# A change to a kernel

A Trainium2 kernel in Tile. Each change is traced through the code before it is run; then its result is given, and at the end why.

## The inputs

From the reference program:

~~~python
D_MODEL = 1024
BATCH = 1
SEQ = 256
DEPTH = 2
PLE_DIM = 256
D_FF = 2816
D_RNN = D_MODEL
RNN_BLOCKS = 16
RNN_BW = D_RNN // RNN_BLOCKS
CONV_W = 4
RG_C = 8.0
N_HEADS = 8
HEAD_DIM = 128
D_ATTN = N_HEADS * HEAD_DIM
Q_BLOCK = 128
N_IN = 2 * D_RNN + 3 * D_ATTN + N_HEADS + 2 * D_MODEL
EPS = 1e-6
GRID_W = 64
CTX_LEN = 256
CONV_WIDTH = 31
CONV_PAD = (CONV_WIDTH - 1) // 2
N_Q_HEADS = 16
N_KV_HEADS = 4
HEAD_DIM_2 = 64
WINDOW = 128
BLOCK = 128
ROPE_BASE = 10000.0
NORM_EPS = 1e-6
N_MOD = 9
N_CONV_LAYERS = (DEPTH + 1) // 2
N_ATTN_LAYERS = DEPTH // 2
Q_DIM = N_Q_HEADS * HEAD_DIM_2
KV_DIM = N_KV_HEADS * HEAD_DIM_2
_drawn_inputs = setup_inputs
def setup_inputs(seed=0):
    out = dict(first_inputs(seed))
    for name, value in second_inputs(seed + 1).items():
        if name != "x":
            out[name + "_2"] = value
    return out
def setup_inputs(seed=0):
    import zlib
    import numpy as np
    out = dict(_drawn_inputs(seed))
    spreads = {}
    factors = {'merge_b': 8.0,
     'rg_ba': 24.613,
     'rg_bx': 8.0,
     'q_norm': 5.802,
     'k_norm': 6.455,
     'ple_norm': 4.62,
     'ple_b_gate': 8.0,
     'conv_pw1_b_2': 8.0,
     'conv_dw_b_2': 5.441,
     'conv_ln_g_2': 2.688,
     'conv_ln_b_2': 7.131,
     'conv_pw2_b_2': 4.57,
     'attn_sink_2': 8.0}
    for name, (base, spread) in spreads.items():
        noise = np.random.default_rng([zlib.crc32(name.encode()), seed]).standard_normal(out[name].shape)
        drawn = base * np.exp(spread * noise) if base else spread * noise
        out[name] = __import__('jax').numpy.asarray(drawn.astype(out[name].dtype))
    for name, factor in factors.items():
        out[name] = (out[name] * factor).astype(out[name].dtype)
    return out
~~~

## The kernel

This version passes the check below. Parts that the changes do not touch are left out, as marked.

~~~python
import math
from contextlib import ExitStack
import numpy as np
import concourse.bass as bass
from concourse import mybir
from concourse._compat import with_exitstack
F32 = mybir.dt.float32
F32R = mybir.dt.float32r
BF16 = mybir.dt.bfloat16
AF = mybir.ActivationFunctionType
ALU = mybir.AluOpType
AX = mybir.AxisListType
PSUM = bass.MemoryType.PSUM
P = 128
D = 1024
KT = 8
S = 256
FF = 2816
FT = 22
EPS = 1e-6
NEG = -1.0e30
RG_C = 8.0
CONVW = 31
CPAD = 15
NPE = 10
NAD = 0
NAF = 1
ULEN = S + 2 * CPAD
_VSPEC = []
for _l in range(2):
# ... lines 31 to 35 left out
    ]
_VSPEC += [("lam", 16), ("final_norm", 8), ("final_g", 8), ("c", 8), ("c_ctx", 8)]
_VSPEC += [(f"norm_g{_l}", 24) for _l in range(2)] + [(f"ada_b{_l}", 72) for _l in range(2)]
_VSPEC += [("pw1_b", 16), ("dw_w", 248), ("dw_b", 8), ("ln_g", 8), ("ln_b", 8), ("pw2_b", 8), ("sink", 16)]
VOFF = {}
NV = 0
# ... lines 42 to 44 left out
_CSPEC = [("ident", 128), ("tri", 128), ("triT", 128), ("sel", 2), ("oneh", 8), ("rot", 128), ("cos", 256), ("sin", 256)]
COFF = {}
NC_ = 0
# ... lines 48 to 50 left out
def _constants():
    c = np.zeros((P, NC_), np.float32)
    def put(n, a):
        o, w = COFF[n]
        c[: a.shape[0], o : o + w] = a
# ... lines 56 to 59 left out
    d = i % 64
    half = (d // 16) % 2
    partner = np.where(half == 0, i + 16, i - 16)
    rot = np.zeros((P, P), np.float32)
    rot[partner, i] = 1.0
# ... lines 65 to 70 left out
    put("cos", np.cos(ang).astype(np.float32))
    put("sin", (np.sin(ang) * np.where(half == 0, -1.0, 1.0)[:, None]).astype(np.float32))
    sel = np.zeros((P, 2), np.float32)
    sel[0::32, 0] = 1.0
# ... lines 75 to 81 left out
def _lay_ffin(w):
    return w.reshape(KT, P, 2, FT, P).transpose(3, 1, 2, 0, 4).reshape(FT, P, 2 * KT * P)
def _lay_ffout(w):
    return w.reshape(2, 11, P, KT, P).transpose(0, 3, 2, 1, 4).reshape(2, KT, P, 11 * P)
def _lay_cols(w, width):
    n = w.shape[1] // width
    return w.reshape(KT, P, n, width).transpose(2, 1, 0, 3).reshape(n, P, KT * width)
def _lay_ws(w):
    n = w.shape[1] // (2 * P)
    return w.reshape(KT, P, n, 2, P).transpose(2, 1, 3, 0, 4).reshape(n, P, 2 * KT * P)
def _col(v):
    return v.reshape(-1, P).T
def layout(inputs):
# ... lines 95 to 100 left out
    def put(n, x):
        o, w = VOFF[n]
        vec[: x.shape[0], o : o + w] = x
# ... lines 104 to 113 left out
    put("lam", _col(a["rg_lambda"].reshape(-1)))
    put("final_norm", _col(a["final_norm"]))
    put("final_g", _col(a["final_g_2"]))
    put("c", _col(a["c_2"][0]))
# ... lines 118 to 127 left out
    for l in range(2):
# ... lines 129 to 138 left out
        out[f"wf{l}"] = _lay_cols(w[:, 5120:5128], 8)[0]
        out[f"ga{l}"] = _lay_ws(w[:, 5128:6152])
        out[f"gb{l}"] = _lay_ws(w[:, 6152:7176])
        rg = np.zeros((2, KT, P, P), np.float32)
# ... lines 143 to 147 left out
        out[f"wrnn{l}"] = _lay_ws(a["w_rnn_out"][l])
        out[f"watt{l}"] = _lay_ws(a["w_attn_out"][l])
        out[f"wo{l}"] = _lay_ws(a["w_o"][l])
        out[f"pg{l}"] = _lay_ws(a["ple_w_gate"][l])
        out[f"pp{l}"] = a["ple_w_proj"][l].reshape(2, P, KT, P).transpose(1, 2, 0, 3).reshape(P, 2048)
        out[f"pT{l}"] = a["p"][l, 0].T.reshape(2, P, S).transpose(1, 0, 2).reshape(P, 2 * S)
        out[f"ada{l}"] = a["ada_w_2"][l].reshape(2, 4, P, 18, 512).transpose(3, 0, 2, 1, 4).reshape(18, 2, P, 2048)
    w = a["conv_pw1_w_2"][0]
    out["pw1"] = w.reshape(KT, P, 2, KT, P).transpose(3, 1, 2, 0, 4).reshape(KT, P, 2048)
    out["pw2"] = _lay_ws(a["conv_pw2_w_2"][0])
    w = a["attn_w_qkv_2"][0]
    heads = [h for t in range(8) for h in (8 * (t // 4) + t % 4, 8 * (t // 4) + 4 + t % 4)]
    wq = w[:, :1024].reshape(1024, 16, 64)[:, heads].reshape(1024, 1024)
    out["aq"] = _lay_ws(wq)
    out["ak"] = _lay_ws(w[:, 1024:1280])
    out["av"] = _lay_cols(w[:, 1280:1536], 256)
    wo = a["attn_w_o_2"][0].reshape(16, 64, 1024)[heads].reshape(1024, 1024)
    out["ao"] = _lay_ws(wo)
    return {k: np.ascontiguousarray(v) for k, v in out.items()}
@with_exitstack
def tile_body(ctx, tc, I, out, stop=None, dbg=None):
    nc = tc.nc
    V, A, G, T = nc.vector, nc.scalar, nc.gpsimd, nc.tensor
    cp = ctx.enter_context(tc.tile_pool(name="cp", bufs=1))
    wp = ctx.enter_context(tc.tile_pool(name="wp", bufs=3))
    big = ctx.enter_context(tc.tile_pool(name="big", bufs=12))
    tp = ctx.enter_context(tc.tile_pool(name="tp", bufs=2))
    sp = ctx.enter_context(tc.tile_pool(name="sp", bufs=4))
    pm = ctx.enter_context(tc.tile_pool(name="pm", bufs=4, space=PSUM))
    pst = ctx.enter_context(tc.tile_pool(name="pst", bufs=4, space=PSUM))
    uid = [0]
    def nm(s):
        uid[0] += 1
        return f"{s}_{uid[0]}"
    X = cp.tile([P, KT, 2 * S], F32, tag="X", name="X")
    vec = cp.tile([P, NV], F32, tag="vec", name="vec")
    nc.sync.dma_start(vec[:, 0:8], I["vec"][:, 0:8])
    for k in range(0, KT, 2):
        nc.sync.dma_start(X[:, k : k + 2, 0:S], I["x0"][:, k : k + 2, :])
    def vc(n, j=0, w=1):
        return vec[:, VOFF[n][0] + j : VOFF[n][0] + j + w]
    ones = cp.tile([P, P], F32, tag="ones", name="ones")
    V.memset(ones, 1.0)
    mhalf = cp.tile([P, 8], F32, tag="mhalf", name="mhalf")
    V.memset(mhalf, -0.5)
    ident = cp.tile([P, P], F32, tag="ident", name="ident")
    sel = cp.tile([P, 2], F32, tag="sel", name="sel")
    identb = cp.tile([P, P], BF16, tag="identb", name="identb")
    tri = cp.tile([P, P], BF16, tag="trib", name="trib")
    triT = cp.tile([P, P], BF16, tag="triTb", name="triTb")
    oneh = cp.tile([40, 8], F32R, tag="onehr", name="onehr")
    def constants():
        nc.sync.dma_start(vec[:, 8:], I["vec"][:, 8:])
        t = bigt([P, NC_])
        nc.sync.dma_start(t, I["cst"])
        c = lambda n: t[:, COFF[n][0] : COFF[n][0] + COFF[n][1]]
        V.tensor_copy(ident, c("ident"))
        V.tensor_copy(sel, c("sel"))
        V.tensor_copy(identb, c("ident"))
        V.tensor_copy(tri, c("tri"))
        V.tensor_copy(triT, c("triT"))
        V.tensor_copy(oneh, c("oneh")[:40])
    def load(src, E=2048):
        raw = wp.tile([P, 2048], F32, tag="wraw", name=nm("wraw"), bufs=2)
        hi = wp.tile([P, 2048], F32R, tag="whi", name=nm("whi"))
        lo = wp.tile([P, 2048], F32R, tag="wlo", name=nm("wlo"))
        nc.sync.dma_start(raw[:, :E], src)
        A.copy(hi[:, :E], raw[:, :E])
        V.tensor_sub(lo[:, :E], raw[:, :E], hi[:, :E])
        return hi, lo
    def mm3(o, wh, wl, xh, xl, start, stop):
        T.matmul(o, wh, xh, start=start, stop=False)
        T.matmul(o, wh, xl, start=False, stop=False)
        T.matmul(o, wl, xh, start=False, stop=stop)
    def ps(tag="mm"):
        pool = {"mm": pm, "st": pst}[tag]
        return pool.tile([P, 512], F32, tag=tag, name=nm("ps" + tag))
    def tmp(w=S, tag=None, dt=F32):
        if tag is None:
            return tp.tile([P, w], dt, tag=f"t{w}", name=nm("tmp"), bufs=5)
        return tp.tile([P, w], dt, tag=tag, name=nm("tmp"))
    def sm(w=2):
        return sp.tile([P, 8], F32, tag="sm", name=nm("sm"))[:, :w]
    def bigt(shape, dt=F32):
        n = 1
        for s_ in shape[1:]:
            n *= s_
        t = big.tile([P, 2048], dt, tag="big", name=nm("big"))[:, :n]
        if len(shape) == 3:
            t = t.rearrange("p (a b) -> p a b", a=shape[1])
        elif len(shape) == 4:
            t = t.rearrange("p (a b c) -> p a b c", a=shape[1], b=shape[2])
        return t
    class Sq:
        def __init__(self):
            self.n = 0
        def add(self, src):
            if self.n == 0:
                self.acc = tmp(S, "acc")
                G.tensor_tensor(out=self.acc, in0=src, in1=src, op=ALU.mult)
            else:
                q = tmp()
                G.tensor_tensor(out=q, in0=src, in1=src, op=ALU.mult)
                G.tensor_tensor(out=self.acc, in0=self.acc, in1=q, op=ALU.add)
            self.n += 1
    def rs_cols(acc, inv, eps):
        p_ = ps("st")
        for m in range(2):
            T.matmul(p_[:, m : m + 1], acc[:, m * P : (m + 1) * P], ones[:, 0:1], start=True, stop=True)
        v = sm()
        V.tensor_scalar(v, p_[:, 0:2], inv, eps, ALU.mult, ALU.add)
        r = sm()
        G.tensor_tensor(out=r, in0=v, in1=mhalf[:, 0:2], op=ALU.pow)
        return r
    def bcast(r):
        p_ = ps("st")
        for m in range(2):
            dg = tmp(P, "dg")
            V.tensor_scalar(dg, ident, r[:, m : m + 1], None, ALU.mult)
            T.matmul(p_[:, m * P : (m + 1) * P], ones, dg, start=True, stop=True)
        R = tmp(S, "R")
        A.copy(R, p_[:, 0:S])
        return R
    def stt(o, a, s, b, op0, op1):
        V.scalar_tensor_tensor(o, a, s, b, op0, op1)
    def split(hi, lo, src):
        A.copy(hi, src)
        V.tensor_sub(lo, src, hi)
    class Pre:
        def __init__(self, gain):
            self.gain = gain
            self.h = None
        def add(self, n):
            if self.h is None:
                self.h = bigt([P, KT, S], F32R)
                self.l = bigt([P, KT, S], F32R)
                self.sq = Sq()
            x = X[:, n, 0:S]
            g = vc(self.gain, n)
            A.activation(self.h[:, n, :], x, AF.Copy, scale=g)
            stt(self.l[:, n, :], x, g, self.h[:, n, :], ALU.mult, ALU.subtract)
            self.sq.add(x)
        def done(self):
            self.r = rs_cols(self.sq.acc, 1.0 / D, EPS)
            self.R = bcast(self.r)
            self.Rb = self.R[:, None, :].to_broadcast([P, 2, S])
    def v2(ap):
        return ap.rearrange("p (a b) -> p a b", a=2)
    def gemm_pair(W, hh, hl, k_last=False):
        wh, wl = W
        b = ps()
        ks = [(j, k) for j in range(2) for k in range(KT - 1)] + [(j, KT - 1) for j in range(2)]
        for j, k in ks:
            o = (j * KT + k) * P
            mm3(b[:, j * S : (j + 1) * S], wh[:, o : o + P], wl[:, o : o + P], hh[:, k, :], hl[:, k, :], j == 0 and k == 0, j == 1 and k == KT - 1)
        return b
    def ffn1st(pre, fi, fo, after, fill=True):
        pre.done()
        ah = [bigt([P, 8, S], F32R) for _ in range(3)]
        al = [bigt([P, 8, S], F32R) for _ in range(3)]
        for f in range(FT):
            b = gemm_pair(load(I[fi][f]), pre.h, pre.l)
            t = tmp(512)
            V.tensor_tensor(out=v2(t), in0=v2(b), in1=pre.Rb, op=ALU.mult)
            sg = tmp()
            A.activation(sg, t[:, 0:S], AF.Silu)
# ... lines 314 to 328 left out
    def softplus_table():
        c2 = cp.tile([P, 16], F32, tag="c2", name="c2")
        lam = vc("lam", 0, 16)
        w = [cp.tile([P, 16], F32, tag=f"spw{i}", name=f"spw{i}") for i in range(4)]
        ab, t, d, e = w
        stt(ab, lam, -1.0, lam, ALU.mult, ALU.max)
        A.activation(t, ab, AF.Tanh, scale=1.0 / 32)
# ... lines 336 to 338 left out
        V.tensor_tensor(out=e, in0=e, in1=d, op=ALU.mult)
# ... lines 340 to 343 left out
        V.tensor_tensor(out=e, in0=e, in1=d, op=ALU.mult)
        atanh2(c2, e, t, d)
        V.tensor_scalar(d, lam, -1.0, 0.0, ALU.mult, ALU.max)
        V.tensor_tensor(out=c2, in0=c2, in1=d, op=ALU.add)
        V.tensor_scalar(c2, c2, 2.0, None, ALU.mult)
        m2 = cp.tile([P, 16], F32, tag="m2", name="m2")
        V.tensor_scalar(m2, c2, -2.0, None, ALU.mult)
        return c2, m2
    def atanh2(o, w, z, h):
        V.tensor_tensor(out=z, in0=w, in1=w, op=ALU.mult)
        V.tensor_scalar(h, z, 2.0 / 15, None, ALU.mult)
        for c in (13, 11, 9, 7, 5, 3):
            stt(h, h, 2.0 / c, z, ALU.add, ALU.mult)
        stt(o, h, 2.0, w, ALU.add, ALU.mult)
    def mix(l, pre, after):
        pre.done()
        hh, hl, R, Rb, r = pre.h, pre.l, pre.R, pre.Rb, pre.r
        iv = sm()
        V.tensor_tensor(out=iv, in0=r, in1=r, op=ALU.mult)
        V.reciprocal(iv, iv)
        em = sp.tile([P, 2], F32, tag="em", name=nm("em"), bufs=1)
        V.tensor_scalar(em, iv, EPS, None, ALU.mult)
        rk = sp.tile([P, 2], F32, tag="rk", name=nm("rk"), bufs=1)
        V.tensor_copy(rk, r)
        fr = tp.tile([P, 64], F32, tag="fr", name=nm("fr"), bufs=1)
        nc.sync.dma_start(fr, I[f"wf{l}"])
        fh = tp.tile([P, 64], F32R, tag="fh", name=nm("fh"), bufs=1)
        fl = tp.tile([P, 64], F32R, tag="fl", name=nm("fl"), bufs=1)
        split(fh, fl, fr)
        pf = ps("st")
# ... lines 374 to 376 left out
        V.tensor_tensor(out=f1, in0=pf[:8, 0:S], in1=R[:8], op=ALU.mult)
        V.tensor_scalar(f1, f1, vec[:8, VOFF[f"f_b{l}"][0] : VOFF[f"f_b{l}"][0] + 1], None, ALU.add)
        stt(f2, f1, -1.0, f1, ALU.mult, ALU.max)
        A.activation(f2, f2, AF.Tanh, scale=0.5)
# ... lines 381 to 383 left out
        V.tensor_tensor(out=f2, in0=f2, in1=f3, op=ALU.mult)
        atanh2(f2, f2, f3, f4)
        V.tensor_scalar(f1, f1, 0.0, None, ALU.min)
        V.tensor_tensor(out=f2, in0=f2, in1=f1, op=ALU.subtract)
        V.tensor_tensor_scan(f1, ones[:8, 0:1].to_broadcast([8, S]), f2, 0.0, ALU.mult, ALU.add)
        dc = tp.tile([40, S], F32R, tag="dc", name=nm("dc"), bufs=1)
        V.tensor_scalar(dc, ones[:40, 0:1].to_broadcast([40, S]), 0.0, None, ALU.mult)
        A.copy(dc[0:8], f1)
        V.tensor_tensor(out=f3, in0=f1, in1=dc[0:8], op=ALU.subtract)
# ... lines 393 to 398 left out
        at = bigt([P, KT, S])
        hb_a = sp.tile([P, 8], F32, tag="hba", name=nm("hba"), bufs=1)
        hb_x = sp.tile([P, 8], F32, tag="hbx", name=nm("hbx"), bufs=1)
        hmb = sp.tile([P, 16], F32, tag="hmb", name=nm("hmb"), bufs=1)
# ... lines 403 to 410 left out
            b = ps("st")
# ... lines 412 to 425 left out
        def lru_back(n):
            u, t_ = xb[:, n, :], th[:, n, :]
            stt(u, u, -1.0, t_, ALU.mult, ALU.mult)
            V.tensor_tensor_scan(t_, at[:, n, :], u, 0.0, ALU.mult, ALU.add)
# ... lines 430 to 436 left out
        def gemm_tok(W):
            wh, wl = W
            b = ps()
            for m in range(2):
                for k in range(KT):
                    hx, lx = hh[:, k, m * P : (m + 1) * P], hl[:, k, m * P : (m + 1) * P]
                    mm3(b[:, m * S : (m + 1) * S], hx, lx, wh[:, k * S : (k + 1) * S], wl[:, k * S : (k + 1) * S], k == 0, k == KT - 1)
            return b
        def qk(c, dst, gain):
            b = gemm_tok(load(I[f"qkv{l}"][c]))
            ss = sm(4)
# ... lines 448 to 458 left out
            pt = ps("st")
# ... lines 460 to 465 left out
        qg = sp.tile([P, 1], F32, tag="qg", name=nm("qg"), bufs=1)
# ... lines 467 to 473 left out
        for c in range(4, 8):
            qk(c, kT, vc(f"k_norm{l}"))
        for c in range(4):
            qk(c, qT, qg)
# ... lines 478 to 483 left out
        def head(h):
            s = ps("st")
            bc = oneh[:, h : h + 1].to_broadcast([40, P])
            T.matmul(s[:, 0:P], identb, tri, start=True, stop=False)
            T.matmul(s[:, 0:P], qT[:, h, 0:P], kT[:, h, 0:P], start=False, stop=False)
            T.matmul(s[:, 0:P], bc, dc[:, 0:P], start=False, stop=True)
            T.matmul(s[:, P : P + S], qT[:, h, P:S], kT[:, h, :], start=True, stop=False)
            T.matmul(s[:, 2 * P : 3 * P], identb, tri, start=False, stop=False)
            T.matmul(s[:, P : P + S], bc, dc, start=False, stop=True)
            mx = sm()
            V.tensor_reduce(mx[:, 0:1], s[:, 0:P], AX.X, ALU.max, negate=True)
            V.tensor_reduce(mx[:, 1:2], s[:, P : 3 * P], AX.X, ALU.max, negate=True)
            p_ = tmp(512)[:, 0 : 3 * P]
            sm_ = sm()
            A.activation(p_[:, 0:P], s[:, 0:P], AF.Exp, bias=mx[:, 0:1], accum_out=sm_[:, 0:1])
            A.activation(p_[:, P : 3 * P], s[:, P : 3 * P], AF.Exp, bias=mx[:, 1:2], accum_out=sm_[:, 1:2])
            rc = sm()
            V.reciprocal(rc, sm_)
            V.tensor_scalar(p_[:, 0:P], p_[:, 0:P], rc[:, 0:1], None, ALU.mult)
            V.tensor_scalar(p_[:, P : 3 * P], p_[:, P : 3 * P], rc[:, 1:2], None, ALU.mult)
            pt = ps("st")
            for j in range(3):
                T.transpose(pt[:, j * P : (j + 1) * P], p_[:, j * P : (j + 1) * P], ident)
            pT = tmp(512)[:, 0 : 3 * P]
            A.copy(pT, pt[:, 0 : 3 * P])
            o = ps("st")
            v0, v1 = vt[:, 0, h * P : (h + 1) * P], vt[:, 1, h * P : (h + 1) * P]
            T.matmul(o[:, 0:P], v0, pT[:, 0:P], start=True, stop=True)
            T.matmul(o[:, P:S], v0, pT[:, P:S], start=True, stop=False)
            T.matmul(o[:, P:S], v1, pT[:, S : 3 * P], start=False, stop=True)
            A.copy(oh[:, h, :], o[:, 0:S])
            V.tensor_tensor(out=ol[:, h, :], in0=o[:, 0:S], in1=oh[:, h, :], op=ALU.subtract)
        def rgate(c):
            b = gemm_pair(load(I[f"rgate{l}"][c]), hh, hl)
            t = tmp(512)
            V.tensor_tensor(out=v2(t), in0=v2(b), in1=Rb, op=ALU.mult)
            A.activation(t, t, AF.Gelu_apprx_tanh)
            g = ya[:, 2 * c : 2 * c + 2, :].rearrange("p a b -> p (a b)")
            V.tensor_tensor(out=g, in0=g, in1=t, op=ALU.mult)
            split(yh[:, 2 * c : 2 * c + 2, :].rearrange("p a b -> p (a b)"), yl[:, 2 * c : 2 * c + 2, :].rearrange("p a b -> p (a b)"), g)
        tg = [bigt([P, KT, S]), bigt([P, KT, S])]
        def mgate(i, c):
            b = gemm_pair(load(I[("ga", "gb")[i] + str(l)][c]), hh, hl)
            t = tmp(512)
            V.tensor_tensor(out=v2(t), in0=v2(b), in1=Rb, op=ALU.mult)
            for j in range(2):
                n = 2 * c + j
                A.activation(tg[i][:, n, :], t[:, j * S : (j + 1) * S], AF.Tanh, bias=hmb[:, i * 8 + n : i * 8 + n + 1], scale=0.5)
        for c in range(4):
            head(2 * c)
# ... lines 534 to 540 left out
        for c in range(4):
            b = gemm_pair(load(I[f"watt{l}"][c]), oh, ol)
            g = tg[1][:, 2 * c : 2 * c + 2, :].rearrange("p a b -> p (a b)")
            stt(g, g, 1.0, b, ALU.add, ALU.mult)
        mh = bigt([P, KT, S], F32R)
        ml = bigt([P, KT, S], F32R)
        for c in range(4):
            b = gemm_pair(load(I[f"wrnn{l}"][c]), yh, yl)
            g0 = tg[0][:, 2 * c : 2 * c + 2, :].rearrange("p a b -> p (a b)")
            g1 = tg[1][:, 2 * c : 2 * c + 2, :].rearrange("p a b -> p (a b)")
            stt(g0, g0, 1.0, b, ALU.add, ALU.mult)
            V.tensor_tensor(out=g0, in0=g0, in1=g1, op=ALU.add)
            split(mh[:, 2 * c : 2 * c + 2, :].rearrange("p a b -> p (a b)"), ml[:, 2 * c : 2 * c + 2, :].rearrange("p a b -> p (a b)"), g0)
        for c in range(4):
            b = gemm_pair(load(I[f"wo{l}"][c]), mh, ml)
            for j in range(2):
                x = X[:, 2 * c + j, 0:S]
                stt(x, b[:, j * S : (j + 1) * S], 0.5, x, ALU.mult, ALU.add)
                after.add(2 * c + j)
    def ple(l, pre, after):
        pre.done()
        praw = tmp(512)
        nc.sync.dma_start(praw, I[f"pT{l}"])
        phl = bigt([P, 4, S], F32R)
        ph, pl = phl[:, 0:2, :], phl[:, 2:4, :]
        split(ph.rearrange("p a b -> p (a b)"), pl.rearrange("p a b -> p (a b)"), praw)
        hb = sp.tile([P, 8], F32, tag="hba", name=nm("hba"), bufs=1)
        V.tensor_scalar(hb, vc(f"ple_b{l}", 0, 8), 0.5, None, ALU.mult)
        wh, wl = load(I[f"pp{l}"])
        pj = bigt([P, KT, S])
        for c in range(4):
            q = ps()
            for j in range(2):
                for k in range(2):
                    o = ((2 * c + j) * 2 + k) * P
                    mm3(q[:, j * S : (j + 1) * S], wh[:, o : o + P], wl[:, o : o + P], ph[:, k, :], pl[:, k, :], k == 0, k == 1)
            A.copy(pj[:, 2 * c : 2 * c + 2, :].rearrange("p a b -> p (a b)"), q)
        for c in range(4):
            b = gemm_pair(load(I[f"pg{l}"][c]), pre.h, pre.l)
            t = tmp(512)
            V.tensor_tensor(out=v2(t), in0=v2(b), in1=pre.Rb, op=ALU.mult)
            for j in range(2):
                n = 2 * c + j
                tj = t[:, j * S : (j + 1) * S]
                A.activation(tj, tj, AF.Tanh, bias=hb[:, n : n + 1], scale=0.5)
                stt(tj, tj, 1.0, pj[:, n, :], ALU.add, ALU.mult)
                x = X[:, n, 0:S]
                stt(x, tj, 0.5, x, ALU.mult, ALU.add)
                after.add(n)
    mods = cp.tile([P, 2, 72, 2], F32, tag="mods", name="mods")
    cs = cp.tile([P, KT, 32], F32, tag="cs", name="cs")
    def ada(l, b):
        p_ = ps("st")
        for h in range(2):
            raw = bigt([P, 2048])
            nc.sync.dma_start(raw, I[f"ada{l}"][b, h])
            for g in range(4):
                T.matmul(p_[32 * g : 32 * g + 32, :], cs[:, 4 * h + g, :], raw[:, g * 512 : (g + 1) * 512], start=h == 0, stop=h == 1, tile_position=(0, 32 * g))
        row = tmp(512)
        A.copy(row, p_)
        q = ps("st")
        for j in range(4):
            T.matmul(q[:, 2 * j : 2 * j + 2], row[:, j * P : (j + 1) * P], sel, start=True, stop=True)
        ab = vc(f"ada_b{l}", 4 * b, 4)
        V.tensor_tensor(out=mods[:, l, 4 * b : 4 * b + 4, :], in0=q[:, 0:8].rearrange("p (a b) -> p a b", b=2), in1=ab[:, :, None].to_broadcast([P, 4, 2]), op=ALU.add)
    todo = [(l, b) for l in range(2) for b in range(18)]
    def filler(n):
        for _ in range(min(n, len(todo))):
            ada(*todo.pop(0))
    class Stat:
        def __init__(self, s=0):
            self.sq = Sq()
            self.s = s
        def add(self, n):
            self.sq.add(X[:, n, self.s * S : (self.s + 1) * S])
    def col(s):
        return slice(s * S, (s + 1) * S)
    def prepare(l):
        for i in range(3):
            sc = mods[:, l, 24 * i + 8 : 24 * i + 16, :]
            stt(sc, sc, 1.0, vc(f"norm_g{l}", 8 * i, 8)[:, :, None].to_broadcast([P, 8, 2]), ALU.add, ALU.mult)
            if i != 1:
                gt = mods[:, l, 24 * i + 16 : 24 * i + 24, :]
                V.tensor_scalar(gt, gt, 0.5, None, ALU.mult)
    def mod(l, i, what, n, s):
        j = 24 * i + 8 * what + n
        return mods[:, l, j, s : s + 1]
    class Act:
        def __init__(self, nt=KT):
            self.hs = [bigt([P, 4, 512], F32R) for _ in range((nt + 3) // 4)]
            self.ls = [bigt([P, 4, 512], F32R) for _ in range((nt + 3) // 4)]
        def h(self, n, c):
            return self.hs[n // 4][:, n % 4, c]
        def l(self, n, c):
            return self.ls[n // 4][:, n % 4, c]
    def modnorm(l, i, s, sq, H):
        R = bcast(rs_cols(sq.acc, 1.0 / D, EPS))
        for n in range(KT):
            t = tmp()
            stt(t, X[:, n, col(s)], mod(l, i, 1, n, s), R, ALU.mult, ALU.mult)
            A.activation(H.h(n, col(s)), t, AF.Identity, bias=mod(l, i, 0, n, s))
            stt(H.l(n, col(s)), t, mod(l, i, 0, n, s), H.h(n, col(s)), ALU.add, ALU.subtract)
    class After:
        def __init__(self):
            self.sq = [Sq(), Sq()]
        def add(self, n, s):
            self.sq[s].add(X[:, n, col(s)])
    FULL = [slice(0, 512)]
    HALVES = [col(1), col(0)]
    def pairs(srcs, H, parts, use):
        Ws = [load(s_) for s_ in srcs]
        bs = [(ps(), ps()) for _ in srcs]
        for c in parts:
            for (wh, wl), b in zip(Ws, bs):
                for j in range(2):
                    for k in range(KT):
                        o = (j * KT + k) * P
                        mm3(b[j][:, c], wh[:, o : o + P], wl[:, o : o + P], H.h(k, c), H.l(k, c), k == 0 and c is parts[0], k == KT - 1 and c is parts[-1])
        for i, b in enumerate(bs):
            use(i, *b)
    def ffn2nd(l, i, H, fi, fo, after, both=True):
        w = 512 if both else S
        for r in range(2):
            a = Act(11)
            def use(f, g, u):
                t = tmp(512)[:, :w]
                A.activation(t, g[:, :w], AF.Silu)
                V.tensor_tensor(out=t, in0=t, in1=u[:, :w], op=ALU.mult)
                split(a.h(f, slice(0, w)), a.l(f, slice(0, w)), t)
            f = 0
            while f < 11:
                m = 2 if f == 0 and r == 0 and both else 1
                parts = HALVES if m == 2 else [slice(0, w)]
                pairs([I[fi][11 * r + f + q] for q in range(m)], H, parts, lambda q, g, u, f=f: use(f + q, g, u))
                f += m
                if l == 0 and i == 0 and f >= 3:
                    filler(NAF)
            n = 0
            while n < KT:
                m = 2 if n == 6 and r == 1 and both else 1
                Ws = [load(I[fo][r, n + q], 11 * P) for q in range(m)]
                for c in HALVES if m == 2 else [slice(0, w)]:
                    for q, (wh, wl) in enumerate(Ws):
                        b = ps()
                        for j in range(11):
                            mm3(b[:, c], wh[:, j * P : (j + 1) * P], wl[:, j * P : (j + 1) * P], a.h(j, c), a.l(j, c), j == 0, j == 10)
                        for s in (1, 0):
                            if c.start <= s * S < c.stop:
                                x = X[:, n + q, col(s)]
                                stt(x, b[:, col(s)], mod(l, i, 2, n + q, s), x, ALU.mult, ALU.add)
                                if r == 1:
                                    after.add(n + q, s)
                n += m
    def conformer(l, H, after):
        C = [bigt([P, 4, 512]) for _ in range(2)]
        aux = bigt([P, 4, 512])
        acc = aux[:, 0, :]
        whl = aux[:, 3, 0 : 2 * KT * CONVW].rearrange("p (a b) -> p a b", a=2)
        A.copy(whl[:, 0, :].bitcast(F32R), vc("dw_w", 0, KT * CONVW))
        V.tensor_tensor(out=whl[:, 1, :], in0=vc("dw_w", 0, KT * CONVW), in1=whl[:, 0, :], op=ALU.subtract)
        hbg = sp.tile([P, 8], F32, tag="hba", name=nm("hbg"), bufs=1)
        V.tensor_scalar(hbg, vc("pw1_b", 8, 8), 0.5, None, ALU.mult)
        def use(n, u, g):
            t = tmp(512)
            A.activation(t, g, AF.Tanh, bias=hbg[:, n : n + 1], scale=0.5)
            V.tensor_scalar(t, t, 0.5, 0.5, ALU.mult, ALU.add)
            U = bigt([P, 2, ULEN])
            V.memset(U[:, :, 0:CPAD], 0.0)
            V.memset(U[:, :, CPAD + S : ULEN], 0.0)
            stt(U[:, :, CPAD : CPAD + S], v2(u), vc("pw1_b", n), v2(t), ALU.add, ALU.mult)
            c = C[n // 4][:, n % 4, :]
            w = lambda j: vc("dw_w", n * CONVW + j)
            Us = bigt([P, 2, 2, ULEN], F32R)
            split(Us[:, 0], Us[:, 1], U)
            pc = ps("st")
            for j in range(NPE):
                dg = tp.tile([P, 2, P], F32R, tag="t256", name=nm("dg"), bufs=5)
                for q in range(2):
                    A.activation(dg[:, q, :], ident, AF.Copy, scale=whl[:, q, n * CONVW + j : n * CONVW + j + 1])
                mm3(pc, dg[:, 0, :], dg[:, 1, :], Us[:, 0, :, j : j + S], Us[:, 1, :, j : j + S], j == 0, j == NPE - 1)
            A.activation(c, pc, AF.Identity, bias=vc("dw_b", n))
            for j in range(NPE, CONVW):
                stt(v2(c), U[:, :, j : j + S], w(j), v2(c), ALU.mult, ALU.add)
            if n == 0:
                G.tensor_copy(acc, c)
            else:
                G.tensor_tensor(out=acc, in0=acc, in1=c, op=ALU.add)
        pairs([I["pw1"][0], I["pw1"][1]], H, HALVES, use)
        for n in range(2, KT):
            pairs([I["pw1"][n]], H, FULL, lambda q, u, g: use(n, u, g))
            filler(NAD)
        p_ = ps("st")
        T.matmul(p_, ones, acc, start=True, stop=True)
        mu = aux[:, 1, :]
        A.activation(mu, p_, AF.Copy, scale=1.0 / D)
        sq = aux[:, 2, :]
        for n in range(KT):
            c = C[n // 4][:, n % 4, :]
            V.tensor_tensor(out=c, in0=c, in1=mu, op=ALU.subtract)
            if n == 0:
                A.activation(sq, c, AF.Square)
            else:
                q = tmp(512)
                A.activation(q, c, AF.Square)
                G.tensor_tensor(out=sq, in0=sq, in1=q, op=ALU.add)
        filler(36)
        Z = Act()
        for s in (1, 0):
            R = bcast(rs_cols(sq[:, col(s)], 1.0 / D, EPS))
            for n in range(KT):
                c = C[n // 4][:, n % 4, col(s)]
                stt(c, c, vc("ln_g", n), R, ALU.mult, ALU.mult)
                A.activation(c, c, AF.Silu, bias=vc("ln_b", n))
                split(Z.h(n, col(s)), Z.l(n, col(s)), c)
        bg = sp.tile([P, 16], F32, tag="bg", name=nm("bg"), bufs=1).rearrange("p (a b) -> p a b", b=2)
        V.tensor_tensor(out=bg, in0=mods[:, l, 40:48, :], in1=vc("pw2_b", 0, 8)[:, :, None].to_broadcast([P, 8, 2]), op=ALU.mult)
        def upd(c, b0, b1):
            for j, b in enumerate((b0, b1)):
                n = 2 * c + j
                for s in (1, 0):
                    t = tmp()
                    A.activation(t, b[:, col(s)], AF.Identity, scale=mod(l, 1, 2, n, s), bias=bg[:, n, s : s + 1])
                    x = X[:, n, col(s)]
                    V.tensor_tensor(out=x, in0=x, in1=t, op=ALU.add)
                    after.add(n, s)
        prepare(1)
        for c in range(4):
            pairs([I["pw2"][c]], Z, HALVES if c == 0 else FULL, lambda q, b0, b1: upd(c, b0, b1))
    def attend(l, H, after):
        xs = col(0)
        rt = bigt([P, 640])
        nc.sync.dma_start(rt, I["cst"][:, COFF["rot"][0] :])
        rot, cos, sin = rt[:, 0:P], rt[:, P : P + S], rt[:, P + S :]
        vt = bigt([P, 4, 256])
        wh, wl = load(I["av"][0])
        for h in (1, 0):
            b = ps()
            for m in range(2):
                tb = slice((2 * h + m) * P, (2 * h + m + 1) * P)
                for k in range(KT):
                    mm3(b[:, m * S : (m + 1) * S], H.h(k, tb), H.l(k, tb), wh[:, k * S : (k + 1) * S], wl[:, k * S : (k + 1) * S], k == 0, k == KT - 1)
            A.copy(vt[:, 2 * h : 2 * h + 2, :].rearrange("p a b -> p (a b)"), b)
        def rope(dst, src, scale):
            t = tmp()
            A.activation(t, src, AF.Copy, scale=scale)
            pr = ps("st")
            T.matmul(pr[:, 0:S], rot, t, start=True, stop=True)
            u = tmp()
            V.tensor_tensor(out=u, in0=pr[:, 0:S], in1=sin, op=ALU.mult)
            V.tensor_tensor(out=t, in0=t, in1=cos, op=ALU.mult)
            V.tensor_tensor(out=dst, in0=t, in1=u, op=ALU.add)
        kT = bigt([P, 2, 512])
        def usek(q, b0, b1):
            for t, b in enumerate((b0, b1)):
                A.copy(kT[:, t, P : 3 * P], b[:, col(1)])
                kx = tmp()
                rope(kx, b[:, xs], 1.0)
                G.tensor_copy(kT[:, t, 0:P], kx[:, 0:P])
                G.tensor_copy(kT[:, t, 3 * P : 4 * P], kx[:, P:S])
        pairs([I["ak"][0]], H, HALVES, usek)
        qT = bigt([P, KT, S])
        o = Act()
        heads = [h for t in range(8) for h in (8 * (t // 4) + t % 4, 8 * (t // 4) + 4 + t % 4)]
        def head(t, hf):
            hr = slice(64 * hf, 64 * hf + 64)
            sink = vc("sink", heads[2 * t + hf])
            kt = t // 4
            ss = [ps("st"), ps("st")]
            mx = sm()
            for qb in range(2):
                m = slice(3 * P, 4 * P) if qb == 0 else slice(0, P)
                r = slice(0, 3 * P) if qb == 0 else slice(P, 4 * P)
                q_ = qT[hr, t, qb * P : (qb + 1) * P]
                T.matmul(ss[qb][:, r], q_, kT[hr, kt, r], start=True, stop=True)
                T.matmul(ss[qb][:, m], identb, tri if qb == 0 else triT, start=True, stop=False)
                T.matmul(ss[qb][:, m], q_, kT[hr, kt, m], start=False, stop=True)
                V.tensor_reduce(mx[:, qb : qb + 1], ss[qb], AX.X, ALU.max)
            ng = sm()
            V.tensor_scalar(ng, mx, sink, -1.0, ALU.max, ALU.mult)
            pr = [tmp(512), tmp(512)]
            su = sm()
            for qb in range(2):
                A.activation(pr[qb], ss[qb], AF.Exp, bias=ng[:, qb : qb + 1], accum_out=su[:, qb : qb + 1])
            es = sm()
            A.activation(es, ng, AF.Exp, bias=sink)
            V.tensor_tensor(out=su, in0=su, in1=es, op=ALU.add)
            V.reciprocal(su, su)
            for qb in range(2):
                V.tensor_scalar(pr[qb], pr[qb], su[:, qb : qb + 1], None, ALU.mult)
            pT = []
            for half in range(2):
                pt = ps("st")
                for kb in range(2):
                    for qb in range(2):
                        T.transpose(pt[:, kb * S + qb * P : kb * S + (qb + 1) * P], pr[qb][:, (2 * half + kb) * P : (2 * half + kb + 1) * P], ident)
                e = tmp(512)
                if half == 0:
                    A.copy(e, pt)
                else:
                    V.tensor_copy(e, pt)
                pT.append(e)
            kv = 2 * kt + hf
            for kb in range(4):
                T.matmul(ob[hr, 0:S], vt[:, (0, 2, 3, 1)[kb], kv * 64 : kv * 64 + 64], pT[kb // 2][:, (kb % 2) * S : (kb % 2 + 1) * S], start=kb == 0, stop=kb == 3, tile_position=(0, 64 * hf))
        for c in range(4):
            b = gemm_one(load(I["aq"][c]), H)
            for j in range(2):
                rope(qT[:, 2 * c + j, :], b[:, j * S : (j + 1) * S], 0.125)
        for t in range(KT):
            ob = ps("mm")
            for hf in range(2):
                head(t, hf)
            A.copy(o.h(t, xs), ob[:, xs])
            V.tensor_tensor(out=o.l(t, xs), in0=ob[:, xs], in1=o.h(t, xs), op=ALU.subtract)
        for c in range(4):
            b = gemm_one(load(I["ao"][c]), o)
            for j in range(2):
                n = 2 * c + j
                x = X[:, n, xs]
                stt(x, b[:, j * S : (j + 1) * S], mod(l, 1, 2, n, 0), x, ALU.mult, ALU.add)
                after.add(n, 0)
    def gemm_one(W, H):
        wh, wl = W
        b = ps()
        for j in range(2):
            for k in range(KT):
                o = (j * KT + k) * P
                mm3(b[:, j * S : (j + 1) * S], wh[:, o : o + P], wl[:, o : o + P], H.h(k, col(0)), H.l(k, col(0)), j == 0 and k == 0, j == 1 and k == KT - 1)
        return b
    def dump(s=0):
        for n in range(KT):
            nc.sync.dma_start(out[:, n, :], X[:, n, col(s)])
    pre = Pre("ffn1_norm0")
    for n in range(KT):
        pre.add(n)
    constants()
    V.memset(cs, 0.0)
    for j, n in enumerate(("c", "c_ctx")):
        A.activation(cs[:, :, j], vc(n, 0, 8), AF.Silu)
    c2, m2 = softplus_table()
    for l in range(2):
        p1 = Pre(f"mix_norm{l}")
        ffn1st(pre, f"fi_a{l}", f"fo_a{l}", p1)
        if stop == f"ffn1_{l}":
            return dump()
        p2 = Pre(f"ffn2_norm{l}")
        mix(l, p1, p2)
        if stop == f"mix_{l}":
            return dump()
        p3 = Pre(f"ple_norm{l}")
        ffn1st(p2, f"fi_b{l}", f"fo_b{l}", p3)
        if stop == f"ffn2_{l}":
            return dump()
        if l == 0:
            pre = Pre("ffn1_norm1")
        else:
            nc.sync.dma_start(X[:, :, S : 2 * S], I["ctx0"])
            pre = Stat()
        ple(l, p3, pre)
        if stop == f"ple_{l}":
            return dump()
    filler(len(todo) - 18)
    prepare(0)
    H = Act()
    cur = After()
    for n in range(KT):
        cur.add(n, 1)
    modnorm(0, 0, 1, cur.sq[1], H)
    R = bcast(rs_cols(pre.sq.acc, 1.0 / D, EPS))
    for n in range(KT):
        x = X[:, n, col(0)]
        stt(x, x, vc("final_norm", n), R, ALU.mult, ALU.mult)
        cur.add(n, 0)
    if stop == "first":
        return dump()
    modnorm(0, 0, 0, cur.sq[0], H)
    for l in range(2):
        nxt = After()
        ffn2nd(l, 0, H, f"fi_c{l}", f"fo_c{l}", nxt)
        if stop in (f"b2ffn1_{l}", f"b2ffn1c_{l}"):
            return dump("c" in stop)
        H = Act()
        for s in (1, 0):
            modnorm(l, 1, s, nxt.sq[s], H)
        nxt = After()
        if l == 0:
            conformer(l, H, nxt)
        else:
            attend(l, H, nxt)
        if stop in (f"b2mid_{l}", f"b2midc_{l}"):
            return dump("c" in stop)
        H = Act()
        for s in (1, 0) if l == 0 else (0,):
            modnorm(l, 2, s, nxt.sq[s], H)
        nxt = After()
        ffn2nd(l, 2, H, f"fi_d{l}", f"fo_d{l}", nxt, both=l == 0)
        if stop in (f"b2ffn2_{l}", f"b2ffn2c_{l}"):
            return dump("c" in stop)
        if l == 0:
            H = Act()
            for s in (1, 0):
                modnorm(1, 0, s, nxt.sq[s], H)
    R = bcast(rs_cols(nxt.sq[0].acc, 1.0 / D, EPS))
    for n in range(KT):
        x = X[:, n, col(0)]
        stt(x, x, vc("final_g", n), R, ALU.mult, ALU.mult)
        if n % 2:
            nc.sync.dma_start(out[:, n - 1 : n + 1, :], X[:, n - 1 : n + 1, col(0)])
_OUT = (P, KT, S)
def kernel(**inputs):
    import concourse.bacc as _bacc
    import concourse.tile as _tile
    from concourse.bass_utils import run_bass_kernel_spmd as _run
    arrays = layout(inputs)
    nc = _bacc.Bacc("TRN2", target_bir_lowering=False, num_devices=1)
    I = {n: nc.dram_tensor(n, a.shape, mybir.dt.from_np(a.dtype), kind="ExternalInput").ap() for n, a in arrays.items()}
    out = nc.dram_tensor("out", _OUT, F32, kind="ExternalOutput").ap()
    with _tile.TileContext(nc) as tc:
        tile_body(tc, I, out)
    r = _run(nc, [arrays], core_ids=[0])
    o = r.results[0]["out"]
    return np.ascontiguousarray(o.transpose(2, 1, 0).reshape(1, S, D))
~~~

## The check

Each version is built for the chip and then run in the instruction-level simulator with its race detector on. The run must end, and the outputs must be finite and agree with the reference within bounds. A version can fail by a data race, a semaphore race, a deadlock, NaN or inf, wrong values, a read of memory that it has not written, or a refusal by the build. The simulator fills memory that was never written with NaN and refuses most reads of bytes that still belong to an earlier tile. Tile gives a tile its slot at its first write; tiles of one tag take their slots in the order in which the code first writes them, while other ready work may be reordered; a deadlock over slots is found when the kernel is built.

## Change 1, to the kernel above

~~~diff
--- before.py
+++ after.py
@@ -172,7 +172,7 @@
     wp = ctx.enter_context(tc.tile_pool(name="wp", bufs=3))
     big = ctx.enter_context(tc.tile_pool(name="big", bufs=12))
     tp = ctx.enter_context(tc.tile_pool(name="tp", bufs=2))
-    sp = ctx.enter_context(tc.tile_pool(name="sp", bufs=4))
+    sp = ctx.enter_context(tc.tile_pool(name="sp", bufs=8))
     pm = ctx.enter_context(tc.tile_pool(name="pm", bufs=4, space=PSUM))
     pst = ctx.enter_context(tc.tile_pool(name="pst", bufs=4, space=PSUM))
     uid = [0]
@@ -607,12 +607,32 @@
     def filler(n):
         for _ in range(min(n, len(todo))):
             ada(*todo.pop(0))
-    class Stat:
-        def __init__(self, s=0):
-            self.sq = Sq()
-            self.s = s
+    class Closing:
+        def __init__(self):
+            self.sq, self.gq = Sq(), Sq()
         def add(self, n):
-            self.sq.add(X[:, n, self.s * S : (self.s + 1) * S])
+            x = X[:, n, 0:S]
+            self.sq.add(x)
+            g = vc("final_norm", n)
+            if n == 0:
+                self.ga = tmp(S, "acc")
+                A.activation(self.ga, x, AF.Square, scale=g)
+            else:
+                q = tmp()
+                A.activation(q, x, AF.Square, scale=g)
+                V.tensor_tensor(out=self.ga, in0=self.ga, in1=q, op=ALU.add)
+        def cols(self):
+            r1 = rs_cols(self.sq.acc, 1.0 / D, EPS)
+            p_ = ps("st")
+            for m in range(2):
+                T.matmul(p_[:, m : m + 1], self.ga[:, m * P : (m + 1) * P], ones[:, 0:1], start=True, stop=True)
+            v, r12 = sm(), sm()
+            V.tensor_tensor(out=v, in0=r1, in1=r1, op=ALU.mult)
+            stt(v, p_[:, 0:2], 1.0 / D, v, ALU.mult, ALU.mult)
+            V.tensor_scalar(v, v, EPS, None, ALU.add)
+            G.tensor_tensor(out=r12, in0=v, in1=mhalf[:, 0:2], op=ALU.pow)
+            V.tensor_tensor(out=r12, in0=r12, in1=r1, op=ALU.mult)
+            return r1, r12
     def col(s):
         return slice(s * S, (s + 1) * S)
     def prepare(l):
@@ -633,11 +653,12 @@
             return self.hs[n // 4][:, n % 4, c]
         def l(self, n, c):
             return self.ls[n // 4][:, n % 4, c]
-    def modnorm(l, i, s, sq, H):
-        R = bcast(rs_cols(sq.acc, 1.0 / D, EPS))
+    def modnorm(l, i, s, r, H, gain=None):
+        R = bcast(r)
         for n in range(KT):
             t = tmp()
-            stt(t, X[:, n, col(s)], mod(l, i, 1, n, s), R, ALU.mult, ALU.mult)
+            g = mod(l, i, 1, n, s) if gain is None else gain[:, n : n + 1]
+            stt(t, X[:, n, col(s)], g, R, ALU.mult, ALU.mult)
             A.activation(H.h(n, col(s)), t, AF.Identity, bias=mod(l, i, 0, n, s))
             stt(H.l(n, col(s)), t, mod(l, i, 0, n, s), H.h(n, col(s)), ALU.add, ALU.subtract)
     class After:
@@ -645,17 +666,21 @@
             self.sq = [Sq(), Sq()]
         def add(self, n, s):
             self.sq[s].add(X[:, n, col(s)])
+        def r(self, s):
+            return rs_cols(self.sq[s].acc, 1.0 / D, EPS)
     FULL = [slice(0, 512)]
     HALVES = [col(1), col(0)]
     def pairs(srcs, H, parts, use):
         Ws = [load(s_) for s_ in srcs]
         bs = [(ps(), ps()) for _ in srcs]
         for c in parts:
-            for (wh, wl), b in zip(Ws, bs):
-                for j in range(2):
-                    for k in range(KT):
-                        o = (j * KT + k) * P
-                        mm3(b[j][:, c], wh[:, o : o + P], wl[:, o : o + P], H.h(k, c), H.l(k, c), k == 0 and c is parts[0], k == KT - 1 and c is parts[-1])
+            js = [(W, b[j], j) for W, b in zip(Ws, bs) for j in range(2)]
+            order = [(k, q) for k in range(KT) for q in js]
+            if len(parts) == 1:
+                order = [(k, q) for q in js for k in range(KT)]
+            for k, ((wh, wl), b, j) in order:
+                o = (j * KT + k) * P
+                mm3(b[:, c], wh[:, o : o + P], wl[:, o : o + P], H.h(k, c), H.l(k, c), k == 0 and c is parts[0], k == KT - 1 and c is parts[-1])
         for i, b in enumerate(bs):
             use(i, *b)
     def ffn2nd(l, i, H, fi, fo, after, both=True):
@@ -817,7 +842,8 @@
                 V.tensor_reduce(mx[:, qb : qb + 1], ss[qb], AX.X, ALU.max)
             ng = sm()
             V.tensor_scalar(ng, mx, sink, -1.0, ALU.max, ALU.mult)
-            pr = [tmp(512), tmp(512)]
+            pp = bigt([P, 4, 512])
+            pr = [pp[:, 0, :], pp[:, 1, :]]
             su = sm()
             for qb in range(2):
                 A.activation(pr[qb], ss[qb], AF.Exp, bias=ng[:, qb : qb + 1], accum_out=su[:, qb : qb + 1])
@@ -829,11 +855,11 @@
                 V.tensor_scalar(pr[qb], pr[qb], su[:, qb : qb + 1], None, ALU.mult)
             pT = []
             for half in range(2):
-                pt = ps("st")
+                pt = ps("mm")
                 for kb in range(2):
                     for qb in range(2):
                         T.transpose(pt[:, kb * S + qb * P : kb * S + (qb + 1) * P], pr[qb][:, (2 * half + kb) * P : (2 * half + kb + 1) * P], ident)
-                e = tmp(512)
+                e = pp[:, 2 + half, :]
                 if half == 0:
                     A.copy(e, pt)
                 else:
@@ -895,25 +921,29 @@
             pre = Pre("ffn1_norm1")
         else:
             nc.sync.dma_start(X[:, :, S : 2 * S], I["ctx0"])
-            pre = Stat()
+            cur = After()
+            for n in range(KT):
+                cur.add(n, 1)
+            rctx = sp.tile([P, 2], F32, tag="rctx", name="rctx", bufs=1)
+            V.tensor_copy(rctx, cur.r(1))
+            pre = Closing()
         ple(l, p3, pre)
         if stop == f"ple_{l}":
             return dump()
     filler(len(todo) - 18)
     prepare(0)
     H = Act()
-    cur = After()
-    for n in range(KT):
-        cur.add(n, 1)
-    modnorm(0, 0, 1, cur.sq[1], H)
-    R = bcast(rs_cols(pre.sq.acc, 1.0 / D, EPS))
+    modnorm(0, 0, 1, rctx, H)
+    r1, r12 = pre.cols()
+    gg = sp.tile([P, 8], F32, tag="gg", name="gg", bufs=1)
+    V.tensor_tensor(out=gg, in0=vc("final_norm", 0, 8), in1=mods[:, 0, 8:16, 0], op=ALU.mult)
+    modnorm(0, 0, 0, r12, H, gain=gg)
+    R = bcast(r1)
     for n in range(KT):
         x = X[:, n, col(0)]
         stt(x, x, vc("final_norm", n), R, ALU.mult, ALU.mult)
-        cur.add(n, 0)
     if stop == "first":
         return dump()
-    modnorm(0, 0, 0, cur.sq[0], H)
     for l in range(2):
         nxt = After()
         ffn2nd(l, 0, H, f"fi_c{l}", f"fo_c{l}", nxt)
@@ -921,7 +951,7 @@
             return dump("c" in stop)
         H = Act()
         for s in (1, 0):
-            modnorm(l, 1, s, nxt.sq[s], H)
+            modnorm(l, 1, s, nxt.r(s), H)
         nxt = After()
         if l == 0:
             conformer(l, H, nxt)
@@ -931,7 +961,7 @@
             return dump("c" in stop)
         H = Act()
         for s in (1, 0) if l == 0 else (0,):
-            modnorm(l, 2, s, nxt.sq[s], H)
+            modnorm(l, 2, s, nxt.r(s), H)
         nxt = After()
         ffn2nd(l, 2, H, f"fi_d{l}", f"fo_d{l}", nxt, both=l == 0)
         if stop in (f"b2ffn2_{l}", f"b2ffn2c_{l}"):
@@ -939,8 +969,8 @@
         if l == 0:
             H = Act()
             for s in (1, 0):
-                modnorm(1, 0, s, nxt.sq[s], H)
-    R = bcast(rs_cols(nxt.sq[0].acc, 1.0 / D, EPS))
+                modnorm(1, 0, s, nxt.r(s), H)
+    R = bcast(nxt.r(0))
     for n in range(KT):
         x = X[:, n, col(0)]
         stt(x, x, vc("final_g", n), R, ALU.mult, ALU.mult)
~~~

### Trace

1. Hunks in order.
   - `sp` goes from `bufs=4` to `bufs=8`, which matters for tag `sm`.
   - `Stat` becomes `Closing`, with a second sum `ga` (tag `acc`, 2 slots), temporaries of tag `t256` and a method `cols` (tags `st`, `sm`).
   - `modnorm` takes a column factor `r` and an optional `gain`; `After.r` is added.
   - `pairs` gets a new matmul order over its `mm` banks.
   - `attend.head`: `pr` and `e` move from `t512` to one `big` tile `pp`; `pt` moves from `st` to `mm`.
   - Main body: context statistics are taken before `ple(1)` and kept in `rctx`; `gg` is added; the final-norm scaling of X moves after `modnorm(0, 0, 0, ...)`; calls become `nxt.r(s)`.

2. Space. Growth is four `sm` tiles of 32 B, plus `rctx` and `gg` at 32 B each padded: 192 B. Visible terms: X 16384, `big` 12*8192 = 98304, `wp` 8*8192 = 65536, `t256` 5120, `t512` 10240, `acc` and `R` 4096, `dg` 1024, `fr/fh/fl` 768, `dc` 1024. These give 202496 B. `mods` 1152, `cs` 1024 and the small constants, about 2.9 KB, bring it to about 207500. The printed part of `vec` is 552 columns, 2208 B. The per-layer columns and some small tiles are left out, so the exact total cannot be formed. Against about 208 KiB there are about 3 KB for those. Only an old margin below 192 B would turn the growth into a refusal; no printed line shows one.

3. Can tag `acc` deadlock with two slots? `p3.sq.acc` is first written in `ffn1st(p2, ...)`. At l=1, `cur.add(0, 1)` then takes the other slot, free because `p2.sq.acc` was read by `mix`'s successor `pre.done()` before `p3` began. `cur.r(1)` reads it, and `V.tensor_copy(rctx, cur.r(1))` keeps only the columns. In `ple`, `pre.done()` reads p3's sum before any `after.add`. `Closing.add(0)` first writes `self.sq.acc`, then `self.ga`: both old holders have all their readers earlier in the code. They live until `cols()`, and nothing between them writes an `acc` tile. `gq` never gets an `add`, so it takes no slot. The removed `cur.add(n, 0)` would have been the third holder; it is gone.

4. Who writes what `cur.add(n, 1)` reads? `nc.sync.dma_start(X[:, :, S : 2 * S], I["ctx0"])` stands directly before it, on the same tile, so Tile orders the read after the DMA. `rctx` survives in its own tag with `bufs=1`; `ple` cannot overwrite it.

5. `Closing.add` for n=0: `A.activation(self.ga, x, AF.Square, scale=g)` gives (g x)^2, `g` being a `[P,1]` SBUF column. For n=1..7 a `q` is written and added on V. `x` was updated by `stt(x, tj, 0.5, x, ...)` just before. Two `t256` tiles per call rotate over five slots, each read by the next instruction.

6. Does `cols` give the right factor? With y = x*r1*gf, mean(y^2) = r1^2 * sum((gf x)^2)/D. The code forms `v = r1*r1`, then `(p_ * 1/D) * v`, then `+ EPS`, then the power -0.5, then `* r1`. That is r1*r2. Only one operand of `stt` lies in PSUM, and the GpSimd `pow` reads SBUF only. The two matmuls into `p_` columns 0 and 1 each have `start=True`; the second clears the bank's bits, not its data, as the Trainium skill's PSUM page states, and neither column accumulates further.

7. `gg` is `final_norm * mods[:, 0, 8:16, 0]`. `mod(0, 0, 1, n, 0)` has j = 8+n, so columns n=0..7 match. After `filler(len(todo) - 18)` layer 0 of `mods` is complete, and `prepare(0)` applies norm gain and 1+scale before `gg` is formed. `modnorm(0, 0, 0, r12, H, gain=gg)` thus computes x*gf*scale*r1*r2, plus the shift by `bias=mod(l, i, 0, n, s)`: the old value with another rounding order.

8. Does the later X update race with that read? `modnorm` reads `X[:, n, col(0)]`, then `stt(x, x, vc("final_norm", n), R, ...)` overwrites it; both use tile X, so the WAR is tracked. The residual in `ffn2nd` then sees the normalised X, as before. `r1` must live through `modnorm`: `cols` has taken four `sm` tiles, `bcast` takes none, so its slot is not asked for again. Three `R` tiles pass two slots: the third waits only for the context `modnorm`.

9. `pairs` with HALVES and two sources: `js` has four banks. k=0, c=col(1): four `mm3` with `start=True`, each in its own bank. A middle trip, k=4: no start. Then c=col(0), k=0: start False, and the bits of columns 0..255 are clear since the first start cleared the whole bank, so they overwrite. The last trip, k=7 at `parts[-1]`, stops each bank. Interleaving never mixes two starts within one bank. Four `mm` tiles equal `bufs=4`, as the old `bs` also held across both parts. Two loads take two of three `whi`/`wlo` slots. With one source there are two banks.

10. `pairs` with one part: `order` is j outer, k inner, the old order. `parts[0]` is the same object as `c`, so `is` holds. Tuple unpacking `(k, ((wh, wl), b, j))` fits `(k, (W, b[j], j))`.

11. `big` slots in `attend`: H 4, `rt`, `vt`, `kT`, `qT` make 8. The first two `pp` make 10, then `o.hs[0]` and `o.ls[0]` 12. The third `pp` may need a slot of H: H's last readers are the `aq` matmuls, ahead of every head and needing no new `big` tile. Afterwards 4 + 4 for `o` leaves 4 for `pp`, and each `pp` ends with its head's value matmuls. There is no cycle.

12. `mm` slots: `ob` is requested first but gets its slot at its first matmul, after head 0's two `pt`. Sequence: pt, pt, ob, pt, pt; at most `ob` plus three others. Each `pt` is freed by its copy into `e`, which needs only `pp`. The `pt` banks differ from `ob`'s, so the transposes cannot clear its bits. Each of the four transposes writes its own 128 columns of `pt`.

13. Is every byte of `pp` written before it is read? Slices 0 and 1 are filled by Exp over 512 columns, slices 2 and 3 by the copies of `pt`; the matmul reads `pT[kb // 2]`, all 512 columns. All are F32, matching `ident` and `vt`.

14. Remaining calls: l=1 uses `s` in `(0,)`, and `attend` feeds only `after.add(n, 0)`, so `nxt.r(0)` has a sum. `Stat` has no user left. Eight `sm` slots only loosen rotation.

15. Weighing: no fault was found. The riskiest accesses are the early `cur` sum beside `Closing`'s two sums in a two-slot tag, closed by the copy into `rctx` and by `pre.done()` coming first, and the tight SBUF total with 192 B added. The forecast is that the version builds and agrees with the reference.

Verdict before the run: it passes the check (chance of passing: 88 in 100).

### Result

The version passed the check.

## Why change 1 passed

A near version deadlocked:

~~~text
DeadlockException: Deadlock detected!
Tile tmp_1918_15819 (needed by I-15820, InstTensorTensor from kernel.py::247) is waiting for a slot of tag 'acc' of pool 'tp' (bufs=2); all of that tag's slots are held by tmp_1883_15572, tmp_1884_15574.
Tile whi_1993_16274 (needed by I-16277, InstTensorCopy from kernel.py::215) is waiting for a slot of tag 'whi' of pool 'wp' (bufs=3); all of that tag's slots are held by whi_1970_15974, whi_1973_15980, whi_1982_16192.
Tile wraw_2014_16437 (needed by I-16440, InstDMACopy from kernel.py::214) is waiting for a slot of tag 'wraw' of pool 'wp' (bufs=2); all of that tag's slots are held by wraw_1992_16273, wraw_2003_16355.
[cut]
~~~

From that version to this one:

~~~diff
--- before.py
+++ after.py
@@ -173,5 +173,5 @@
     big = ctx.enter_context(tc.tile_pool(name="big", bufs=12))
     tp = ctx.enter_context(tc.tile_pool(name="tp", bufs=2))
-    sp = ctx.enter_context(tc.tile_pool(name="sp", bufs=4))
+    sp = ctx.enter_context(tc.tile_pool(name="sp", bufs=8))
     pm = ctx.enter_context(tc.tile_pool(name="pm", bufs=4, space=PSUM))
     pst = ctx.enter_context(tc.tile_pool(name="pst", bufs=4, space=PSUM))
@@ -922,4 +922,9 @@
         else:
             nc.sync.dma_start(X[:, :, S : 2 * S], I["ctx0"])
+            cur = After()
+            for n in range(KT):
+                cur.add(n, 1)
+            rctx = sp.tile([P, 2], F32, tag="rctx", name="rctx", bufs=1)
+            V.tensor_copy(rctx, cur.r(1))
             pre = Closing()
         ple(l, p3, pre)
@@ -929,8 +934,5 @@
     prepare(0)
     H = Act()
-    cur = After()
-    for n in range(KT):
-        cur.add(n, 1)
-    modnorm(0, 0, 1, cur.r(1), H)
+    modnorm(0, 0, 1, rctx, H)
     r1, r12 = pre.cols()
     gg = sp.tile([P, 8], F32, tag="gg", name="gg", bufs=1)
~~~

The pass rests on tag `acc`, which has two slots in pool `tp`. `Closing` fills both: `self.sq.acc` and `self.ga` are written from its first `add` and read last in `pre.cols()`. With two slots, the context sum must therefore not be both written and read between `ple` and `pre.cols()`: the `st` and `sm` tiles of `cur.r(1)` would come in code order ahead of those of `cols()`. Here it is written and read before `ple(l, p3, pre)`, and `V.tensor_copy(rctx, cur.r(1))` keeps only its two columns.

The near version ran `cur.add(n, 1)` after `ple` and called `modnorm(0, 0, 1, cur.r(1), H)` before `pre.cols()`. Its message has a Pool `InstTensorTensor` waiting for `acc`, held by `tmp_1883_15572` and `tmp_1884_15574`. Likely these are `self.sq.acc` and `self.ga`, with the waiter being the first product of the context sum.

The reads that would free them sit in `cols()`, whose `st` and `sm` tiles come in code order behind those of `cur.r(1)`, which needs the waiting sum. The rule comes from the message and the stated slot order: a slot frees only after its readers, and tiles of one tag are first written in code order. The `whi` and `wraw` waits are likely consequences. The build stops there, so no program exists. Raising `sp` to 8 adds no `acc` slot; its separate effect is not run.

On a chip. No chip run of this version is shown, and a pass in the simulator leaves that open.

The trace in hindsight. The forecast was right, and step 3 decided it: the context sum is read before `Closing` starts, and nothing writes an `acc` tile before `cols()`.

Step 3 is false in one phrase, that the removed `cur.add(n, 0)` "would have been the third holder". That call stood after the closing sum's reader, which would already have freed both slots. The third claimant in the near version was `cur.add(n, 1)`, placed after `ple`.

Step 2 rested on left-out `vec` columns; its 202496 B, 552 columns and 192 B recount correctly. The pass settles that the space fits at build and that the slot orders of steps 11 and 12 close.

To carry over. When a change keeps a second running sum alive in a two-slot tag, list every first write to that tag before both sums' last reads, and check whether those reads need other tiles queued in code order behind the new claimant.
